# Final layer norm moved from the tensor engine to accumulating activations on ScalarE and two fused VectorE passes

A Trainium2 kernel in raw Bass, reviewed for correctness before it was run.

## The reference

~~~python
import jax, jax.numpy as jnp
from jax import lax
import numpy as np
D_MODEL = 1024
BATCH = 1
SEQ = 1024
DEPTH = 1
ML_WIDTH = D_MODEL // 2
ML_HEADS = 4
ML_HEAD_DIM = ML_WIDTH // ML_HEADS
ML_CHUNK = 128
G_WIDTH = D_MODEL // 4
G_HEADS = 4
G_HEAD_DIM = G_WIDTH // G_HEADS
G_CHUNK = 128
C_WIDTH = D_MODEL // 4
C_GROUPS = 4
CONV_WIDTH = 31
MIX_WIDTH = ML_WIDTH + G_WIDTH + C_WIDTH
P_IN = 4 * ML_WIDTH + 2 * ML_HEADS + 2 * G_WIDTH + 2 * C_WIDTH
N_EXPERTS = 16
N_GROUPS = 4
EXPERTS_PER_GROUP = N_EXPERTS // N_GROUPS
TOP_K = 2
D_EXPERT = D_MODEL // 2
DEEPNORM_ALPHA = (2.0 * DEPTH) ** 0.25
DEEPNORM_BETA = (8.0 * DEPTH) ** -0.25
LN_EPS = 1e-5
kernel_name = "hybrid_mlstm_gmlp_conv_groupmoe_deepnorm"
def layer_norm(x, w, b, eps=LN_EPS):
    xf = x.astype(jnp.float32)
    mu = xf.mean(-1, keepdims=True)
    var = jnp.square(xf - mu).mean(-1, keepdims=True)
    return ((xf - mu) * lax.rsqrt(var + eps) * w.astype(jnp.float32) + b.astype(jnp.float32)).astype(x.dtype)
def mlstm_chunkwise(q, k, v, i_pre, f_pre):
    B_, S_, H_, Dh = q.shape
    L = ML_CHUNK
    NC = S_ // L
    f32 = jnp.float32
    def chunks(t):
        return t.astype(f32).reshape(B_, NC, L, H_, -1).transpose(0, 3, 1, 2, 4)
    q_c = chunks(q)
    k_c = chunks(k) * (Dh ** -0.5)
    v_c = chunks(v)
    logi = i_pre.astype(f32).reshape(B_, NC, L, H_).transpose(0, 3, 1, 2)
    logf = jax.nn.log_sigmoid(f_pre.astype(f32)).reshape(B_, NC, L, H_).transpose(0, 3, 1, 2)
    b = jnp.cumsum(logf, axis=-1)
    g = b[..., -1]
    a = g[..., None] - b + logi
    def step(carry, xs):
        C, n, m = carry
        k_j, v_j, a_j, g_j = xs
        m_new = jnp.maximum(g_j + m, a_j.max(-1))
        w = jnp.exp(a_j - m_new[..., None])
        decay = jnp.exp(g_j + m - m_new)
        C_new = decay[..., None, None] * C + jnp.einsum('bhl,bhld,bhle->bhde', w, k_j, v_j)
        n_new = decay[..., None] * n + jnp.einsum('bhl,bhld->bhd', w, k_j)
        return (C_new, n_new, m_new), (C, n, m)
    init = (jnp.zeros((B_, H_, Dh, Dh), f32), jnp.zeros((B_, H_, Dh), f32), jnp.zeros((B_, H_), f32))
    xs = (jnp.moveaxis(k_c, 2, 0), jnp.moveaxis(v_c, 2, 0), jnp.moveaxis(a, 2, 0), jnp.moveaxis(g, 2, 0))
    _, (C_prev, n_prev, m_prev) = lax.scan(step, init, xs)
    C_prev = jnp.moveaxis(C_prev, 0, 2)
    n_prev = jnp.moveaxis(n_prev, 0, 2)
    m_prev = jnp.moveaxis(m_prev, 0, 2)
    causal = jnp.tril(jnp.ones((L, L), bool))
    log_d = jnp.where(causal, b[..., :, None] - b[..., None, :] + logi[..., None, :], -jnp.inf)
    log_inter = b + m_prev[..., None]
    m_row = jnp.maximum(log_inter, log_d.max(-1))
    p = jnp.einsum('bhcld,bhcsd->bhcls', q_c, k_c) * jnp.exp(log_d - m_row[..., None])
    w_inter = jnp.exp(log_inter - m_row)
    num = jnp.einsum('bhcls,bhcsd->bhcld', p, v_c) + w_inter[..., None] * jnp.einsum('bhcld,bhcde->bhcle', q_c, C_prev)
    den = p.sum(-1) + w_inter * jnp.einsum('bhcld,bhcd->bhcl', q_c, n_prev)
    h = num / jnp.maximum(jnp.abs(den), jnp.exp(-m_row))[..., None]
    return h.transpose(0, 2, 3, 1, 4).reshape(B_, S_, H_ * Dh)
def mixer(x, w_in, b_in, mlstm_norm_w, gmlp_norm_w, gmlp_norm_b, gmlp_ws, gmlp_bs,
          conv_w, conv_b, conv_norm_w, conv_norm_b, w_out):
    B_, S_, _ = x.shape
    proj = x @ w_in + b_in
    sizes = (ML_WIDTH,) * 4 + (ML_HEADS,) * 2 + (G_WIDTH,) * 2 + (C_WIDTH,) * 2
    q, k, v, o, i_pre, f_pre, gu, gv, ca, cb = jnp.split(proj, np.cumsum(sizes)[:-1].tolist(), axis=-1)
    heads = lambda t: t.reshape(B_, S_, ML_HEADS, ML_HEAD_DIM)
    h = mlstm_chunkwise(heads(q), heads(k), heads(v), i_pre, f_pre)
    hh = h.reshape(B_, S_, ML_HEADS, ML_HEAD_DIM)
    mu = hh.mean(-1, keepdims=True)
    var = jnp.square(hh - mu).mean(-1, keepdims=True)
    hh = ((hh - mu) * lax.rsqrt(var + 1e-6)).reshape(B_, S_, ML_WIDTH) * mlstm_norm_w.astype(jnp.float32)
    h_a = (jax.nn.sigmoid(o.astype(jnp.float32)) * hh).astype(x.dtype)
    u = jax.nn.gelu(gu)
    z = layer_norm(jax.nn.gelu(gv), gmlp_norm_w, gmlp_norm_b)
    z = z.reshape(B_, S_ // G_CHUNK, G_CHUNK, G_HEADS, G_HEAD_DIM)
    ws = gmlp_ws * jnp.tril(jnp.ones((G_CHUNK, G_CHUNK), gmlp_ws.dtype))
    z = jnp.einsum('hts,bcshd->bcthd', ws, z) + gmlp_bs.T[:, :, None]
    h_b = u * z.reshape(B_, S_, G_WIDTH)
    c = ca * jax.nn.sigmoid(cb)
    c = lax.conv_general_dilated(c, conv_w[:, None, :], window_strides=(1,),
                                 padding=[(CONV_WIDTH - 1, 0)],
                                 dimension_numbers=('NWC', 'WIO', 'NWC'),
                                 feature_group_count=C_WIDTH) + conv_b
    h_c = jax.nn.silu(layer_norm(c, conv_norm_w, conv_norm_b))
    return jnp.concatenate([h_a, h_b, h_c], axis=-1) @ w_out
def moe(x, router_w, router_b, w_gate, w_up, w_down):
    B_, S_, D_ = x.shape
    xt = x.reshape(B_ * S_, D_)
    s = jax.nn.sigmoid(xt.astype(jnp.float32) @ router_w.astype(jnp.float32))
    sel = s + router_b.astype(jnp.float32)
    gscore = lax.top_k(sel.reshape(-1, N_GROUPS, EXPERTS_PER_GROUP), 2)[0].sum(-1)
    gidx = jnp.argmax(gscore, axis=-1)
    in_group = (jnp.arange(N_EXPERTS) // EXPERTS_PER_GROUP)[None, :] == gidx[:, None]
    _, eidx = lax.top_k(jnp.where(in_group, sel, -jnp.inf), TOP_K)
    gate = jnp.take_along_axis(s, eidx, axis=1)
    gate = gate / gate.sum(-1, keepdims=True)
    combine = (jax.nn.one_hot(eidx, N_EXPERTS, dtype=jnp.float32) * gate[..., None]).sum(1).astype(x.dtype)
    out = jnp.zeros_like(xt)
    for e in range(N_EXPERTS):
        hid = jax.nn.silu(xt @ w_gate[e]) * (xt @ w_up[e])
        out = out + combine[:, e:e + 1] * (hid @ w_down[e])
    return out.reshape(B_, S_, D_)
def setup_inputs(seed: int = 0) -> dict:
    key = jax.random.key(seed)
    ks = jax.random.split(key, 24)
    f32 = jnp.float32
    nrm = lambda k, shape, scale: jax.random.normal(k, shape, f32) * scale
    L = DEPTH
    x = nrm(ks[0], (BATCH, SEQ, D_MODEL), 1.0)
    v_lo = 2 * ML_WIDTH
    w_in = nrm(ks[1], (L, D_MODEL, P_IN), D_MODEL ** -0.5)
    w_in = w_in.at[:, :, v_lo:v_lo + ML_WIDTH].multiply(DEEPNORM_BETA)
    f_lo = 4 * ML_WIDTH + ML_HEADS
    b_in = nrm(ks[2], (L, P_IN), 0.02).at[:, f_lo:f_lo + ML_HEADS].add(jnp.linspace(3.0, 6.0, ML_HEADS))
    mlstm_norm_w = 1.0 + nrm(ks[3], (L, ML_WIDTH), 0.02)
    gmlp_norm_w = 1.0 + nrm(ks[4], (L, G_WIDTH), 0.02)
    gmlp_norm_b = nrm(ks[5], (L, G_WIDTH), 0.02)
    gmlp_ws = nrm(ks[6], (L, G_HEADS, G_CHUNK, G_CHUNK), G_CHUNK ** -0.5)
    gmlp_bs = 1.0 + nrm(ks[7], (L, G_HEADS, G_CHUNK), 0.02)
    conv_w = nrm(ks[8], (L, CONV_WIDTH, C_WIDTH), CONV_WIDTH ** -0.5)
    conv_b = nrm(ks[9], (L, C_WIDTH), 0.02)
    conv_norm_w = 1.0 + nrm(ks[10], (L, C_WIDTH), 0.02)
    conv_norm_b = nrm(ks[11], (L, C_WIDTH), 0.02)
    w_out = nrm(ks[12], (L, MIX_WIDTH, D_MODEL), MIX_WIDTH ** -0.5 * DEEPNORM_BETA)
    ln1_w = 1.0 + nrm(ks[13], (L, D_MODEL), 0.02)
    ln1_b = nrm(ks[14], (L, D_MODEL), 0.02)
    router_w = nrm(ks[15], (D_MODEL, N_EXPERTS), D_MODEL ** -0.5)
    router_b = nrm(ks[16], (N_EXPERTS,), 0.01)
    w_gate = nrm(ks[17], (L, N_EXPERTS, D_MODEL, D_EXPERT), D_MODEL ** -0.5)
    w_up = nrm(ks[18], (L, N_EXPERTS, D_MODEL, D_EXPERT), D_MODEL ** -0.5)
    w_down = nrm(ks[19], (L, N_EXPERTS, D_EXPERT, D_MODEL), D_EXPERT ** -0.5 * DEEPNORM_BETA)
    ln2_w = 1.0 + nrm(ks[20], (L, D_MODEL), 0.02)
    ln2_b = nrm(ks[21], (L, D_MODEL), 0.02)
    return {"x": x, "w_in": w_in, "b_in": b_in, "mlstm_norm_w": mlstm_norm_w,
            "gmlp_norm_w": gmlp_norm_w, "gmlp_norm_b": gmlp_norm_b, "gmlp_ws": gmlp_ws, "gmlp_bs": gmlp_bs,
            "conv_w": conv_w, "conv_b": conv_b, "conv_norm_w": conv_norm_w, "conv_norm_b": conv_norm_b,
            "w_out": w_out, "ln1_w": ln1_w, "ln1_b": ln1_b, "router_w": router_w, "router_b": router_b,
            "w_gate": w_gate, "w_up": w_up, "w_down": w_down, "ln2_w": ln2_w, "ln2_b": ln2_b}
def reference(x, w_in, b_in, mlstm_norm_w, gmlp_norm_w, gmlp_norm_b, gmlp_ws, gmlp_bs,
              conv_w, conv_b, conv_norm_w, conv_norm_b, w_out, ln1_w, ln1_b, router_w, router_b,
              w_gate, w_up, w_down, ln2_w, ln2_b):
    for l in range(DEPTH):
        y = mixer(x, w_in[l], b_in[l], mlstm_norm_w[l], gmlp_norm_w[l], gmlp_norm_b[l], gmlp_ws[l], gmlp_bs[l],
                  conv_w[l], conv_b[l], conv_norm_w[l], conv_norm_b[l], w_out[l])
        x = layer_norm(DEEPNORM_ALPHA * x + y, ln1_w[l], ln1_b[l])
        y = moe(x, router_w, router_b, w_gate[l], w_up[l], w_down[l])
        x = layer_norm(DEEPNORM_ALPHA * x + y, ln2_w[l], ln2_b[l])
    return x
_drawn_inputs = setup_inputs
def setup_inputs(seed=0):
    import zlib
    import numpy as np
    out = dict(_drawn_inputs(seed))
    spreads = {}
    factors = {'mlstm_norm_w': 4.084,
     'gmlp_norm_w': 8.0,
     'gmlp_norm_b': 5.277,
     'gmlp_bs': 8.0,
     'conv_b': 2.928,
     'conv_norm_w': 4.363,
     'conv_norm_b': 4.345,
     'ln2_w': 2.952,
     'ln2_b': 2.749}
    for name, (base, spread) in spreads.items():
        noise = np.random.default_rng([zlib.crc32(name.encode()), seed]).standard_normal(out[name].shape)
        drawn = base * np.exp(spread * noise) if base else spread * noise
        out[name] = __import__('jax').numpy.asarray(drawn.astype(out[name].dtype))
    for name, factor in factors.items():
        out[name] = (out[name] * factor).astype(out[name].dtype)
    return out
~~~

## The kernel before

This version passed the check below.

Parts that the change does not touch are left out, as marked.

~~~python
from contextlib import ExitStack
import concourse.bass as bass
import numpy as np
from concourse import mybir
F32 = mybir.dt.float32
F32R = mybir.dt.float32r
I32 = mybir.dt.int32
BF16 = mybir.dt.bfloat16
ALU = mybir.AluOpType
AF = mybir.ActivationFunctionType
AX = mybir.AxisListType
P = 128
D = 1024
SEQ = 1024
KC = D // P
T = SEQ // P
HEADS = 4
DH = 128
MLW = HEADS * DH
GW = 256
GHD = GW // HEADS
CW = 256
TAPS = 31
NE = 16
NG = 4
EG = NE // NG
DE = 512
FC = DE // P
ALPHA = 2.0 ** 0.25
LN_EPS = 1e-5
ML_EPS = 1e-6
KSCALE = DH ** -0.5
NEG = -1.0e30
TILES_MAX = (2 * SEQ + NE * (P - 1)) // P
SMALL = 1160
UNITS = 12
C_Q, C_K, C_V, C_O, C_GATE = 0, MLW, 2 * MLW, 3 * MLW, 4 * MLW
C_GU = C_GATE + 2 * HEADS
C_GV = C_GU + GW
C_CA = C_GV + GW
GROUPS = [(C_GATE, 2 * HEADS + GW), (C_GV, GW), (C_CA, 2 * CW), (C_Q, MLW), (C_K, MLW), (C_V, MLW), (C_O, MLW)]
JOBS = 8
DH2 = DE // 2
PASSES = ((0, 0), (1, 0), (0, 1))
PRIMED = 1
ADDED = 32
class Chunk:
    def __init__(self, c, n, r):
        self.c, self.n, self.r, self.b = c, n, r, n % 2
    def plus(self, d):
        n = self.n + d
        return Chunk(self.c + d, n, self.r + (n // 2 - self.n // 2))
def chunk_steps(eng, step, own=None):
    def settled(c, n, r):
        if own:
# ... lines 56 to 68 left out
class Links:
    def __init__(self, eng, sem, name):
# ... lines 71 to 73 left out
        self.base = 0
    def done(self, ins):
        self.n += 1
        ins.then_inc(self.sem, 1)
        return self.base + self.n
    def link(self, ins):
        self.eng.wait_ge(self.sem, self.done(ins))
    def settle(self):
        if self.n:
# ... lines 83 to 85 left out
def hybrid_kernel(nc, x, w_in, b_in, mlstm_norm_w, gmlp_norm_w, gmlp_norm_b, gmlp_ws, gmlp_bs,
# ... lines 87 to 89 left out
    with ctx:
        def sb(name, shape, dt=F32):
            return ctx.enter_context(nc.sbuf_tensor(name, shape, dt))
        def sem(name):
            return ctx.enter_context(nc.semaphore(name))
        def dram(name, shape, dt=F32):
            return nc.dram_tensor(name, shape, dt, kind="Internal").ap()
# ... lines 97 to 112 left out
        WR = sb("split_weights", [P, 24576], F32R)
        XR = sb("split_rows", [P, 2, KC, P], F32R)
        HR = sb("split_hidden", [P, 2, FC, P], F32R)
# ... lines 116 to 127 left out
        NF = 9130
# ... lines 129 to 157 left out
        NC_ = T * HEADS
# ... lines 159 to 219 left out
        C = at("b", HEADS, DH + 1)
# ... lines 221 to 263 left out
        psum = ctx.enter_context(nc.psum_tensor("banks", [P, 8, 512], F32))
# ... lines 265 to 279 left out
        SMALL_LOADS = len(small_loads)
# ... lines 281 to 285 left out
        proj_done, proj_read = sem("projected"), sem("projection_read")
        act_done = sem("projection_activated")
        og_ready = sem("output_gate_ready")
        ev_out = [sem(f"spill{i}_stored") for i in range(4)]
        dve_own, act_own = sem("dve_own"), sem("act_own")
        ws_ready, ws_read = sem("ws_transposed"), sem("ws_copied")
        gv_stats, gv_rstd, z_ready, z_mixed, hb_ready, hb_out = (
            sem(n) for n in ("gv_stats", "gv_rstd", "z_ready", "z_mixed", "hb_ready", "hb_stored"))
        g_ln, g_logf, g_sums, g_u, g_uT, g_cm, g_back, g_m, g_bc, g_w, g_we, g_wk, g_nmT, g_nm, nm_out = (
            sem(n) for n in ("gate_log", "logf_ready", "gate_sums", "gate_u", "gate_u_transposed",
                             "cummax_ready", "cummax_back", "m_ready", "m_broadcast", "gate_args", "gate_weights",
                             "state_weights", "negM_transposed", "negM_rows", "negM_stored"))
        xT_free = sem("x_rows_used")
        cv_sum, cv_mid, cv_sq, cv_var, cv_rstd, cv_norm, cv_done = (
            sem(n) for n in ("conv_sums", "conv_centred", "conv_squares", "conv_variance", "conv_rstd",
                             "conv_normed", "conv_branch_done"))
        kq_in, v_in, nm_in, og_hb_in, x_in = (
            [sem(f"{n}_loaded{b}") for b in range(2)] for n in ("kq", "v", "negM", "gate_hb", "x"))
        fin_std = sem("ln2_deviation")
        y_summed, taps_done = sem("out_projection_summed"), sem("taps_done")
        ones_col = sem("value_ones_column")
        kT_ps, kT_sb, nm_masked, e_sb, st_ps, pt_sb, ii_ps, inter_sb, num_sb, vw_sb, state_ps, c_sb = (
            sem(n) for n in ("k_transposed", "kT_copied", "negM_masked", "decays_ready", "scores_ready",
                             "weighted_scores_ready", "numerators_ready", "inter_scaled", "numerators_summed",
                             "weighted_v_ready", "state_products_ready", "state_updated"))
        h_stats, h_std, ha_ready, hT_ps, xr_hi, xr_lo, y_half = (
            sem(n) for n in ("head_stats", "head_deviation", "ha_ready", "h_transposed", "h_hi", "h_lo", "out_projected"))
        r_stats, r_std, x1_ready, x1_out, x1T_ps, x1T_sb, lg_ps, lg_read = (
            sem(n) for n in ("ln1_stats", "ln1_deviation", "x1_ready", "x1_stored", "x1_transposed", "x1T_copied",
                             "logits_ready", "logits_read"))
        x1_half, x1T_half_ps, x1T_half = (sem(n) for n in ("last_x1_half_ready", "last_x1_half_transposed", "last_x1T_half_copied"))
        ln1_in = sem("ln1_rows_loaded")
        rt_exp, dispatch_ready, rank_ps, hot_ready, tok_ps, tok_ready = (
            sem(n) for n in ("router_exp", "dispatch_ready", "ranks_ready", "one_hots_ready", "tokens_summed", "tokens_ready"))
        xw_hi, xw_lo, xw_used = sem("expert_hi"), sem("expert_lo"), sem("expert_units_used")
        idx_ready, xe_in, xeT_ps, xe_hi, xe_lo = (
            sem(n) for n in ("tile_tokens_ready", "rows_gathered", "rows_transposed", "rows_hi", "rows_lo"))
        rows_filled = sem("unused_rows_filled")
        first_hot_ready, first_ps, first_tok_ready, first_T, first_hi, first_lo, ntiles_ready = (
            sem(n) for n in ("first_one_hots_ready", "first_tokens_summed", "first_tokens_ready", "first_half_transposed",
                             "first_half_hi", "first_half_lo", "tile_counts_ready"))
        gates_ready, gates_out, gate_idx_ready, gate_in, sum_index_ready, out_idx_ready, acc_done = (
            sem(n) for n in ("gates_ready", "gates_stored", "gate_tokens_ready", "gates_gathered", "sum_index_ready",
                             "tile_sums_ready", "sums_complete"))
        gate_ps, up_ps, sil_sb, hid_sb, hidT_ps, hr_hi, hr_lo, y_ps, y_sb, y_out = (
            sem(n) for n in ("gate_ready", "up_ready", "silu_ready", "hidden_ready", "hidden_transposed", "hidden_hi",
                             "hidden_lo", "down_ready", "down_copied", "down_stored"))
        fin_stats, bias_ready, fin_diag, fin_ps, out_ready, stored = (
            sem(n) for n in ("ln2_stats", "bias_parts_ready", "ln2_scales_ready", "result_summed", "result_ready", "stored"))
        block = ctx.enter_context(nc.Block())
        waits_passed = sem("waits_passed")
        def wait_apart(eng, signal, count):
            eng.wait_ge(signal, count)
            eng.sem_inc(waits_passed, 1)
        def staged_unit(n):
            return stage[:, staged_slot(n), :]
        def staged_slot(n):
            return 8 + n if n < 4 else n % 8
        def staged_count(n):
            return 16 * (1 if n < 4 else n // 8 + (1 if n % 8 < 4 else 2))
        up_bank, hidT_bank = (1, 7), (6, 0)
        WORD = T ** (NE // 2) - 1
        WOUT_SLOT = (0, 1, 2, 3, 8, 9, 10, 11)
        BEFORE = [staged_count(n) // 16 for n in (32, 33, 34, 35, 20, 21, 22, 23)] + [2] * 4
        O_BANK = (2, 3, 4, 2, 3, 4, 6, 7)
        def unit_source(e, u):
            if u < 8:
# ... lines 353 to 361 left out
        def wait_unit_used(eng, u, e, g):
            if u % 4 == 3:
                eng.wait_ge((gate_ps, up_ps, y_ps)[u // 4], (2 * g + 2) if u // 4 == 1 else (g + 1))
            else:
                eng.wait_ge(xw_used, e * 9 + (u // 4) * 3 + u % 4 + 1)
        def each_tile(eng, regs, body, own=None):
            g_reg, low, high = (eng.alloc_register(f"{regs}_{n}") for n in ("tile", "counts", "later_counts"))
            eng.reg_mov(g_reg, 0)
# ... lines 370 to 394 left out
        def load_unit(sp, e, u):
            sp.dma_start(unit_slot(u), unit_source(e, u)).then_inc(st_full[u], 16)
        def sp_experts(sp):
            sp.wait_ge(lg_ps, PRIMED + T)
            sp.wait_ge(x1_out, PRIMED + 32 * T)
            for u in range(8, UNITS):
                load_unit(sp, 0, u)
            sp.wait_ge(gates_ready, 1)
            sp.dma_start(gate_dram[P:P + SEQ, :].rearrange("(t p) e -> p t e", p=P), rt[:, 2]).then_inc(gates_out, 16)
            with sp.Fori(1, NE) as i:
                e = sp.snap(i, min_val=1, max_val=NE - 1)
                for u in range(UNITS):
                    sp.wait_ge(xw_lo, UNITS * (e - 1) + u + 1)
                    load_unit(sp, e, u)
            sp.wait_ge(xw_lo, UNITS * NE)
            sp.wait_ge(acc_done, 1)
            for t in range(T):
                sp.dma_start(final(t), acc_dram[P + t * P:P + (t + 1) * P, :]).then_inc(st_full[t], 16)
            for t in range(T):
                sp.wait_ge(out_ready, t + 1)
                sp.dma_start(out_tiles[t], final(t)).then_inc(stored, 16)
            sp.wait_ge(stored, 16 * T)
        def final(t):
            return arena[:, t * D:(t + 1) * D]
        bias_rows = whole[0:3, 0:D]
        bias_part = [arena[0:3, 8192 + i * 512:8192 + (i + 1) * 512].bitcast(BF16) for i in range(3)]
        bias_rest = arena[0:3, 9728:9728 + D]
        bias_sum = arena[0:3, 9728 + D:9728 + 2 * D]
        scales = [sil[:, i * P:(i + 1) * P] for i in range(2)]
        def pool_experts(pool, own):
            def gather(j):
                pool.wait_ge(xe_in, 16 * j)
                pool.tensor_copy(tok1, tok[:, bass.ds(j, 1)]).then_inc(idx_ready, 1)
                pool.wait_ge(xeT_ps, j)
                wait_apart(pool, idx_ready, j)
                pool.indirect_dma_start(out=xe, out_offset=None, in_=x1_dram,
                                        in_offset=bass.IndirectOffsetOnAxis(ap=tok1, axis=0)).then_inc(xe_in, 16)
            def gather_gates(j, first=False):
                if not first:
                    pool.wait_ge(gate_in, 16 * j)
                pool.tensor_copy(tok_gate, tok[:, bass.ds(j, 1)]).then_inc(gate_idx_ready, 1)
                wait_apart(pool, gate_idx_ready, j + 1)
                pool.indirect_dma_start(out=gate_rows, out_offset=None, in_=gate_dram,
                                        in_offset=bass.IndirectOffsetOnAxis(ap=tok_gate, axis=0)).then_inc(gate_in, 16)
            def add_rows(g):
                pool.wait_ge(y_out, ADDED + 16 * g)
                pool.tensor_copy(tok_out, tok_sums[:, bass.ds(g, 1)]).then_inc(out_idx_ready, 1)
                pool.wait_ge(y_sb, PRIMED + g + 1)
                wait_apart(pool, out_idx_ready, g + 1)
                pool.indirect_dma_start(out=acc_dram, out_offset=bass.IndirectOffsetOnAxis(ap=tok_out, axis=0), in_=ys,
                                        in_offset=None, compute_op=ALU.add).then_inc(y_out, 16)
            def body(e, g, last, more):
                if more or not last:
# ... lines 448 to 460 left out
            for i, src in enumerate((ln2_w[0], ln2_b[0])):
                pool.dma_start(ln2[:, i, :], src.partition_broadcast(P)).then_inc(y_out, 16)
            pool.wait_ge(sum_index_ready, 1)
            pool.wait_ge(ntiles_ready, 1)
# ... lines 465 to 469 left out
        def pe_experts(pe):
# ... lines 471 to 524 left out
                            last = pe.matmul(bank(2 + half), HR[:, hx, f, :], wd[:, hw, f, half * 512:half * 512 + 512],
                                             start=(f == 0 and i == 0), stop=(f == FC - 1 and i == 2))
                    if last_tile and f < FC - 1:
                        last.then_inc(xw_used, 1)
                last.then_inc(y_ps, 1)
            pe.wait_ge(xe_in, 16)
            for k in range(KC):
                last = pe.transpose(psum[:, 4 + k // 4, (k % 4) * P:(k % 4 + 1) * P], xe[:, k:D:KC], ident[:, :])
                if k == KC // 2 - 1:
                    last.then_inc(first_T, 1)
            last.then_inc(xeT_ps, 1)
            pe.wait_ge(hot_ready, 1)
            for i in range(2 * T):
                last = pe.matmul(bank(2)[:, 0:64], hot_lo[:, i, :], hot_hi[:, i, :], start=(i == 0), stop=(i == 2 * T - 1))
            last.then_inc(tok_ps, 1)
            pe.wait_ge(ntiles_ready, 1)
            pe.wait_ge(xw_lo, 4)
            each_tile(pe, "pe", body)
            pe.wait_ge(bias_ready, 1)
            for t in range(T):
                if t >= 3:
                    pe.wait_ge(out_ready, t - 2)
                for half in range(2):
                    pe.matmul(bank(2 * (t % 3) + half), ones_bf[0:3, :], bias_rows[:, half * 512:half * 512 + 512], start=True, stop=False)
                pe.wait_ge(fin_diag, t + 1)
                for half in range(2):
                    last = pe.matmul(bank(2 * (t % 3) + half), scales[t % 2], final(t)[:, half * 512:half * 512 + 512], start=False, stop=True)
                last.then_inc(fin_ps, 1)
        def expert_hi(act, e, u, before):
            act.wait_ge(st_full[u], (e + (BEFORE[u] + 1)) * 16)
            if before:
                wait_unit_used(act, u, *before)
            act.activation(unit_split(u, 0), unit_slot(u), AF.Copy).then_inc(xw_hi, 1)
        def expert_lo(dve, e, u, count):
            dve.wait_ge(xw_hi, count)
            dve.tensor_tensor(unit_split(u, 1), unit_slot(u), unit_split(u, 0).bitcast(F32), ALU.subtract).then_inc(xw_lo, 1)
        def act_experts(act, own):
            def split_hi(e, u, before):
                expert_hi(act, e, u, before)
            act.wait_ge(lg_read, PRIMED + T)
            act.activation(rt[:, 0], logits, AF.Exp, scale=-1.0).then_inc(rt_exp, 1)
            for u in range(4, UNITS):
                split_hi(0, u, None)
            def rows_hi(j):
                act.wait_ge(xeT_ps, j + 1)
                act.activation(XR[:, 0], psum[:, 4:6, :].rearrange("p a (k n) -> p (a k) n", n=P), AF.Copy).then_inc(xe_hi, 1)
            for half, transposed, signal in ((0, first_T, first_hi), (1, xeT_ps, xe_hi)):
                act.wait_ge(transposed, 1)
                act.activation(XR[:, 0, half * 4:half * 4 + 4, :], bank(4 + half).rearrange("p (k n) -> p k n", n=P), AF.Copy).then_inc(signal, 1)
            def hidden_hi(g, a):
                act.wait_ge(hidT_ps, 2 * g + a + 1)
                act.activation(HR[:, 0, 2 * a:2 * a + 2], bank(hidT_bank[a])[:, 0:DH2].rearrange("p (f n) -> p f n", f=2), AF.Copy).then_inc(hr_hi, 1)
            def body(e, g, last_tile, more):
                def split(*units):
# ... lines 579 to 581 left out
                act.wait_ge(gate_ps, g + 1)
                act.activation(sil, bank(0), AF.Silu).then_inc(sil_sb, 1)
                split(0, 1)
                hidden_hi(g, 0)
                split(2)
                hidden_hi(g, 1)
                split(3)
                act.wait_ge(up_ps, 2 * g + 2)
                rows_hi(g + 1)
                split(4, 5, 6, 7)
                act.wait_ge(y_ps, g + 1)
                act.wait_ge(y_out, ADDED + g * 16)
                act.wait_ge(gate_in, g * 16 + 16)
                act.activation(ys, psum[:, 2:4, :].rearrange("p a n -> p (a n)"), AF.Copy,
                               scale=gate_rows[:, bass.ds(e, 1)]).then_inc(y_sb, 1)
                split(8, 9, 10, 11)
            act.wait_ge(ntiles_ready, 1)
            each_tile(act, "act", body, own)
            def result(t):
                act.wait_ge(fin_ps, t + 1)
                act.activation(final(t), psum[:, 2 * (t % 3):2 * (t % 3) + 2, :].rearrange("p a n -> p (a n)"), AF.Copy).then_inc(out_ready, 1)
            for t in range(T):
                act.wait_ge(fin_stats, t + 1)
                act.activation(rs_f[:, t:t + 1], mv_f[:, t, 1:2], AF.Sqrt, bias=LN_EPS / ALPHA ** 2).then_inc(fin_std, 1)
                if t > 0:
                    result(t - 1)
            result(T - 1)
        def dve_experts(dve, own):
            def rtv(i):
                return rt[:, i]
            def grp(v):
                return v.rearrange("p t (g e) -> p (t g) e", g=NG)
            def over(v, n):
                return v.unsqueeze(2).to_broadcast([P, T, n])
            dve.wait_ge(rt_exp, 1)
            dve.wait_ge(small_in, 16 * SMALL_LOADS)
            own.link(dve.tensor_scalar(rtv(0), rtv(0), 1.0, None, ALU.add))
            own.link(dve.reciprocal(rtv(0), rtv(0)))
            own.link(dve.tensor_tensor(rtv(1), rtv(0), rb.unsqueeze(1).to_broadcast([P, T, NE]), ALU.add))
            v = grp(rtv(1))
            dve.tensor_tensor(pairs[:, :, 0:3], v[:, :, 0:3], v[:, :, 1:4], ALU.add)
            dve.tensor_tensor(pairs[:, :, 3:5], v[:, :, 0:2], v[:, :, 2:4], ALU.add)
            own.link(dve.tensor_tensor(pairs[:, :, 5:6], v[:, :, 0:1], v[:, :, 3:4], ALU.add))
            own.link(dve.tensor_reduce(gsc.rearrange("p t g -> p (t g)"), pairs, AX.X, ALU.max))
            def first_max(dst, src, desc, n):
# ... lines 627 to 657 left out
            own.link(dve.reciprocal(mx, mx))
            dve.scalar_tensor_tensor(rtv(2), rtv(2), 1.0 / ALPHA, over(mx, NE), ALU.mult, ALU.mult).then_inc(gates_ready, 1)
            own.link(dve.tensor_tensor(more_than, cnt[:, 0:1, :].rearrange("p a e -> p (a e)").unsqueeze(2).to_broadcast([P, NE, T - 1]),
                                       i_thr.unsqueeze(1).to_broadcast([P, NE, T - 1]), ALU.is_gt))
# ... lines 662 to 685 left out
            for half, copied, signal in ((0, first_hi, first_lo), (1, xe_hi, xe_lo)):
                dve.wait_ge(copied, 1)
                dve.tensor_tensor(XR[:, 1, half * 4:half * 4 + 4, :], bank(4 + half).rearrange("p (k n) -> p k n", n=P),
                                  XR[:, 0, half * 4:half * 4 + 4, :].bitcast(F32), ALU.subtract).then_inc(signal, 1)
            dve.wait_ge(tok_ps, 1)
            own.link(dve.tensor_copy(tok_sum, bank(2)[:, 0:64]))
# ... lines 692 to 697 left out
            def rows_lo(j):
                dve.wait_ge(xe_hi, j + 1)
                dve.tensor_tensor(XR[:, 1], psum[:, 4:6, :].rearrange("p a (k n) -> p (a k) n", n=P), XR[:, 0].bitcast(F32),
                                  ALU.subtract).then_inc(xe_lo, 1)
            for u in range(4, UNITS):
                split_lo(0, u)
            dve.wait_ge(ntiles_ready, 1)
            def hidden(g, a):
                half = slice(a * DH2, (a + 1) * DH2)
                dve.wait_ge(up_ps, 2 * g + a + 1)
                dve.wait_ge(sil_sb, g + 1)
                dve.tensor_tensor(hid[:, half], sil[:, half], bank(up_bank[a])[:, 0:DH2], ALU.mult).then_inc(hid_sb, 1)
            def hidden_lo(g, a):
                dve.wait_ge(hr_hi, 2 * g + a + 1)
                dve.tensor_tensor(HR[:, 1, 2 * a:2 * a + 2], bank(hidT_bank[a])[:, 0:DH2].rearrange("p (f n) -> p f n", f=2),
                                  HR[:, 0, 2 * a:2 * a + 2].bitcast(F32), ALU.subtract).then_inc(hr_lo, 1)
            def body(e, g, last_tile, more):
                def split(*units):
                    if last_tile and more:
                        for u in units:
                            split_lo(e + 1, u)
                hidden(g, 0)
                split(0)
                hidden_lo(g, 0)
                hidden(g, 1)
                split(1)
                hidden_lo(g, 1)
                split(2, 3)
                rows_lo(g + 1)
                split(4, 5, 6, 7, 8, 9, 10, 11)
            each_tile(dve, "dve", body, own)
            dve.wait_ge(y_out, ADDED)
            b, b_rest = ln2[0:3, 1, :], bias_rest
            own.link(dve.tensor_copy(bias_part[0], b))
            own.link(dve.tensor_tensor(b_rest, b, bias_part[0], ALU.subtract))
            own.link(dve.tensor_copy(bias_part[1], b_rest))
            own.link(dve.tensor_tensor(b_rest, b_rest, bias_part[1], ALU.subtract))
            own.link(dve.tensor_copy(bias_part[2], b_rest))
            own.link(dve.tensor_scalar(bias_sum, bias_part[0], ident[0:3, 0:1], None, ALU.mult))
            own.link(dve.scalar_tensor_tensor(bias_sum, bias_part[1], ident[0:3, 1:2], bias_sum, ALU.mult, ALU.add))
            dve.scalar_tensor_tensor(bias_rows, bias_part[2], ident[0:3, 2:3], bias_sum, ALU.mult, ALU.add).then_inc(bias_ready, 1)
            for t in range(T):
                dve.wait_ge(st_full[t], 16 * (BEFORE[t] + NE + 1))
                for i in range(2):
                    last = dve.bn_stats(st_c[:, i, :], final(t)[:, i * 512:(i + 1) * 512])
                wait_apart(dve, dve_own, own.done(last))
                dve.bn_aggr(mv_f[:, t, :], st_c).then_inc(fin_stats, 1)
                dve.wait_ge(fin_stats, t + 1)
                own.link(dve.scalar_tensor_tensor(final(t), final(t), mv_f[:, t, 0:1], ln2[:, 0, :], ALU.subtract, ALU.mult))
                r = rs_f[:, t:t + 1]
                dve.wait_ge(fin_std, t + 1)
                own.link(dve.reciprocal(r, r))
                if t >= 2:
                    dve.wait_ge(fin_ps, t - 1)
                dve.tensor_scalar(scales[t % 2], ident[:, :], r, None, ALU.mult).then_inc(fin_diag, 1)
        @block.sync
        def _(sp):
            def load_x_tile(t):
                sp.dma_start(stage[:, t, :], x_tiles[t]).then_inc(st_full[t], 16)
            load_x_tile(0)
            n = 0
            for c0, width in GROUPS:
                for u in range(4):
                    if 4 <= n < 12:
                        sp.wait_ge(xt_ready, n % 8 + 1)
                    elif n >= 12:
                        sp.wait_ge(w_lo, n - 8 + 1)
                    sp.dma_start(staged_unit(n)[:, 0:2 * width].rearrange("p (k n) -> p k n", k=2),
                                 win_v[:, 2 * u:2 * u + 2, c0:c0 + width]).then_inc(st_full[staged_slot(n)], 16)
                    n += 1
                if n == 4:
                    for t in range(1, T):
                        load_x_tile(t)
            def load_wout(ks):
                for k in ks:
                    sp.dma_start(stage[:, WOUT_SLOT[k], :], wout_v[k]).then_inc(st_full[WOUT_SLOT[k]], 16)
            sp.wait_ge(w_lo, n)
            load_wout(range(4))
# ... lines 776 to 922 left out
        def _(pe):
            pe.wait_ge(made, 2)
            def transpose_x(t):
                pe.wait_ge(st_full[t], 16)
                if t >= 2:
                    pe.wait_ge(xt_lo, t - 1)
# ... lines 929 to 931 left out
                last.then_inc(xt_ready, 1)
            def group(g, width, features, turn=0, first=False, jobs=range(JOBS)):
                for j in jobs:
                    if not (first and j < 4):
# ... lines 936 to 960 left out
            pe.wait_ge(small_in, 16 * SMALL_LOADS)
            pe.transpose(bank(5)[:, 0:80], packed, ident[0:80, 0:80]).then_inc(ws_ready, 1)
            group(1, GROUPS[1][1], False)
            pe.wait_ge(g_logf, 1)
            pe.matmul(bank(5)[:, 0:NC_], tri[:, :], gt[:, 2, :], start=True, stop=True)
            pe.matmul(bank(5)[:, NC_:2 * NC_], ones[:, :], gt[:, 2, :], start=True, stop=True).then_inc(g_sums, 1)
            group(2, GROUPS[2][1], True, turn=2)
            pe.wait_ge(g_u, 1)
            pe.transpose(bank(5)[0:NC_, 128:256], uS, ident[:, :])
            pe.transpose(bank(5)[0:NC_, 256:384], gt[:, 6, :], ident[:, :]).then_inc(g_uT, 1)
            group(3, GROUPS[3][1], True)
            pe.wait_ge(g_cm, 1)
            pe.transpose(bank(5)[:, 384:384 + NC_], gT[0:NC_, 0, :], ident[0:NC_, 0:NC_])
            pe.transpose(bank(5)[0:1, 448:448 + NC_], gT[0:NC_, 1, 0:1], ident[0:NC_, 0:NC_]).then_inc(g_back, 1)
            pe.wait_ge(z_ready, 1)
            pe.wait_ge(ws_read, 1)
            for h in range(HEADS - 1):
                pe.matmul(bank((4, 6, 7)[h]), wsT[:, h, :], gvs[:, :, h * GHD:(h + 1) * GHD], start=True, stop=True).then_inc(z_mixed, 1)
            group(4, GROUPS[4][1], False)
            pe.wait_ge(hb_ready, 1)
            pe.matmul(bank(4), wsT[:, HEADS - 1, :], gvs[:, :, (HEADS - 1) * GHD:HEADS * GHD], start=True, stop=True).then_inc(z_mixed, 1)
            pe.wait_ge(g_m, 1)
            pe.matmul(bank(5)[:, 64:64 + 2 * NC_], ones[0:1, :], grow[0:1, 1:3, :], start=True, stop=True).then_inc(g_bc, 1)
            group(5, GROUPS[5][1], False)
            def gate_product(j, ks=range(KC)):
# ... lines 986 to 1000 left out
            pe.wait_ge(g_w, 1)
            pe.transpose(bank(5)[0:NC_, 0:P], gt[:, 0, :], ident[:, :]).then_inc(g_nmT, 1)
            def channel_sums(src, signal):
                for half in range(2):
# ... lines 1005 to 1149 left out
        def _(act):
            own = Links(act, act_own, "act_links")
            def x_hi(t):
                act.wait_ge(xt_ready, t + 1)
                b = 4 + 2 * (t % 2)
                act.activation(xT[:, 0, :, t * P:(t + 1) * P], psum[:, b:b + 2, :].rearrange("p a (k n) -> p (a k) n", n=P),
                               AF.Copy).then_inc(xt_hi, 1)
            def split_hi(g, u):
                n, width = 4 * g + u, GROUPS[g][1]
                act.wait_ge(st_full[staged_slot(n)], staged_count(n))
                if g and u < 3:
                    act.wait_ge(w_free, 3 * (g - 1) + u + 1)
                elif g:
                    act.wait_ge(proj_done, JOBS * g)
                act.activation(wc[:, 0, 2 * u:2 * u + 2, 0:width],
                               staged_unit(n)[:, 0:2 * width].rearrange("p (k n) -> p k n", k=2), AF.Copy).then_inc(w_hi, 1)
            act.dma_start(*first_bias).then_inc(bias_in, 16)
            x_hi(0)
# ... lines 1168 to 1170 left out
            for g in range(2):
# ... lines 1172 to 1179 left out
                if g == 0:
                    own.link(act.activation(gt[:, 0, :].rearrange("p (t h) -> p t h", t=T), gates[:, :, HEADS:2 * HEADS], AF.Abs))
                    own.link(act.activation(gt[:, 0, :], gt[:, 0, :], AF.Exp, scale=-1.0))
                    act.activation(gt[:, 1, :], gt[:, 0, :], AF.Ln, bias=1.0).then_inc(g_ln, 1)
            for j in range(4):
                act.wait_ge(proj_read, 2 * JOBS + j + 1)
# ... lines 1186 to 1188 left out
            own.link(act.activation(rs_a, mv_a[:, :, 1], AF.Ln, bias=LN_EPS))
            act.activation(rs_a, rs_a, AF.Exp, scale=-0.5).then_inc(gv_rstd, 1)
            for u in range(4):
                split_hi(3, u)
# ... lines 1193 to 1201 left out
            act.wait_ge(g_nmT, 1)
            act.activation(gT[0:NC_, 2, :], bank(5)[0:NC_, 0:P], AF.Copy).then_inc(g_nm, 1)
            def copy_kT(ch):
                act.wait_ge(kT_ps, ch.c + 1)
                act.activation(kT, bank(0).rearrange("p (h n) -> p h n", h=HEADS), AF.Copy).then_inc(kT_sb, 1)
            for j in range(1, 4):
                output_gate(j)
# ... lines 1209 to 1215 left out
            own.link(act.activation(cv[:, 0, :], psum[:, 6:8, :].rearrange("p a n -> p (a n)"), AF.Ln, scale=1.0 / CW, bias=LN_EPS))
            act.activation(cv[:, 0, :], cv[:, 0, :], AF.Exp, scale=-0.5).then_inc(cv_rstd, 1)
            def split_wout(ks):
                for k in ks:
                    s = WOUT_SLOT[k]
                    act.wait_ge(st_full[s], 16 * BEFORE[s])
                    if k < KC - 1:
                        act.wait_ge(xT_free, k + 1)
                    else:
                        act.wait_ge(proj_done, JOBS * 7)
                    act.activation(wo[:, 0, k, :], stage[:, s, :], AF.Copy).then_inc(w_hi, 1)
            def decays(ch):
                act.wait_ge(nm_masked, ch.c + 1)
# ... lines 1229 to 1241 left out
            def deviation(dst, var, eps, stats, count, signal):
                act.wait_ge(stats, count)
                act.activation(dst, var, AF.Sqrt, bias=eps).then_inc(signal, 1)
            def copy_x1T(ch):
                if ch.n == T - 1:
                    act.wait_ge(x1T_half_ps, 1)
                    act.wait_ge(lg_ps, PRIMED + ch.c)
                    act.activation(x1T[:, 0:512], bank(2), AF.Copy).then_inc(x1T_half, 1)
                    act.wait_ge(x1T_ps, PRIMED + ch.c + 1)
                    act.activation(x1T[:, 512:D], bank(3), AF.Copy).then_inc(x1T_sb, 1)
                    return
                act.wait_ge(x1T_ps, PRIMED + ch.c + 1)
                act.wait_ge(lg_ps, PRIMED + ch.c)
                act.activation(x1T, psum[:, 2:4, :].rearrange("p a n -> p (a n)"), AF.Copy).then_inc(x1T_sb, 1)
            def split_h(ch):
                hi = XRb[ch.b][:, 0]
# ... lines 1258 to 1261 left out
                act.activation(hi[:, 4:6, :], bank(1)[:, 0:256].rearrange("p (h n) -> p h n", h=2), AF.Copy)
                act.activation(hi[:, 6:8, :], acc[:, :, bass.ds(ch.c * P, P)], AF.Copy).then_inc(xr_hi, 1)
            def step(ch):
                n = ch.n
# ... lines 1266 to 1308 left out
        def _(dve):
            own = Links(dve, dve_own, "dve_links")
            own.link(dve.memset(gT[:, 2, :], 0.0))
            def x_lo(t):
                dve.wait_ge(xt_hi, t + 1)
                b = 4 + 2 * (t % 2)
                dve.tensor_tensor(xT[:, 1, :, t * P:(t + 1) * P], psum[:, b:b + 2, :].rearrange("p a (k n) -> p (a k) n", n=P),
                                  xT[:, 0, :, t * P:(t + 1) * P].bitcast(F32), ALU.subtract).then_inc(xt_lo, 1)
            def split_lo(g, u):
                n, width = 4 * g + u, GROUPS[g][1]
                dve.wait_ge(w_hi, n + 1)
                dve.tensor_tensor(wc[:, 1, 2 * u:2 * u + 2, 0:width],
                                  staged_unit(n)[:, 0:2 * width].rearrange("p (k n) -> p k n", k=2),
                                  wc[:, 0, 2 * u:2 * u + 2, 0:width].bitcast(F32), ALU.subtract).then_inc(w_lo, 1)
            x_lo(0)
            for u in range(4):
# ... lines 1325 to 1332 left out
            for g in range(2):
                for t in range(T):
# ... lines 1335 to 1348 left out
                    if g == 1 and t == 3:
                        dve.wait_ge(g_ln, 1)
                        dve.scalar_tensor_tensor(tab(2), f_pre, 0.0, tab(1), ALU.min, ALU.subtract).then_inc(g_logf, 1)
                if g == 0:
                    dve.wait_ge(small_in, 16 * SMALL_LOADS)
# ... lines 1354 to 1423 left out
            def gate_args():
# ... lines 1425 to 1431 left out
                dve.scalar_tensor_tensor(w4[:, 3, :], gt[:, 3, :], -1.0, gt[:, 7, :], ALU.mult, ALU.subtract)
                dve.tensor_scalar(gt[:, 0, :], gt[:, 7, :], -1.0, None, ALU.mult).then_inc(g_w, 1)
            def weigh_og(j):
                s = j % 4
                dve.wait_ge(act_done, 2 * T + 4 + j + 1)
                dve.tensor_tensor(ev[:, s, :], ev[:, s, :], mlw, ALU.mult).then_inc(og_ready, 1)
            def split_wout(ks):
                for k in ks:
                    dve.wait_ge(w_hi, 28 + k + 1)
                    dve.tensor_tensor(wo[:, 1, k, :], stage[:, WOUT_SLOT[k], :], wo[:, 0, k, :].bitcast(F32), ALU.subtract).then_inc(w_lo, 1)
            def weigh_scores(ch):
                v = nm[ch.b]
# ... lines 1444 to 1459 left out
            def divide(ch):
# ... lines 1461 to 1468 left out
                for h in range(HEADS):
                    last = dve.bn_stats(st_b[:, h, :], ha[:, h, :])
                wait_apart(dve, dve_own, own.done(last))
                for h in range(HEADS):
                    last = dve.bn_aggr(mv_b[:, h, :], st_b[:, h, :])
# ... lines 1474 to 1485 left out
            for g in range(3, 7):
                for j in range(JOBS):
# ... lines 1488 to 1496 left out
                    elif g == 3:
                        dve.tensor_scalar(ev[:, s % 4, :], bank(j % 4), bq_fm[:, j // 2:j // 2 + 1], None, ALU.add).then_inc(proj_read, 1)
                    else:
                        dve.tensor_tensor(ev[:, s % 4, :], bank(j % 4), b_tm[:, g - 2, :], ALU.add).then_inc(proj_read, 1)
# ... lines 1501 to 1629 left out
_INS = ["x", "w_in", "b_in", "mlstm_norm_w", "gmlp_norm_w", "gmlp_norm_b", "gmlp_ws", "gmlp_bs", "conv_w", "conv_b",
        "conv_norm_w", "conv_norm_b", "w_out", "ln1_w", "ln1_b", "router_w", "router_b", "w_gate", "w_up", "w_down",
        "ln2_w", "ln2_b"]
def kernel(**inputs):
# ... lines 1634 to 1637 left out
    for name in _INS:
        a = np.ascontiguousarray(inputs[name])
        arrays[f"in_{name}"] = a
        args.append(nc.dram_tensor(f"in_{name}", a.shape, mybir.dt.from_np(a.dtype), kind="ExternalInput").ap())
    args.append(nc.dram_tensor("out_dram", (1, SEQ, D), F32, kind="ExternalOutput").ap())
# ... lines 1643 to 1646 left out
~~~

## The change

The closing layer norm no longer uses matmuls: the split bias rows, the diagonal scale matrices and the PSUM round trip are dropped. ScalarE now computes the negated mean with a scaled Copy and an accumulator output, then the sum of squared deviations with a biased Square, then the deviation with Sqrt. VectorE finishes each tile in place as (v − mean)·w, then ·1/std + b. The mean of tile i is issued before the squares of tile i−1, so that ScalarE need not wait out its own pipeline.

~~~diff
--- before.py
+++ after.py
@@ -300,9 +300,8 @@
             sem(n) for n in ("conv_sums", "conv_centred", "conv_squares", "conv_variance", "conv_rstd",
                              "conv_normed", "conv_branch_done"))
         kq_in, v_in, nm_in, og_hb_in, x_in = (
             [sem(f"{n}_loaded{b}") for b in range(2)] for n in ("kq", "v", "negM", "gate_hb", "x"))
-        fin_std = sem("ln2_deviation")
         y_summed, taps_done = sem("out_projection_summed"), sem("taps_done")
         ones_col = sem("value_ones_column")
         kT_ps, kT_sb, nm_masked, e_sb, st_ps, pt_sb, ii_ps, inter_sb, num_sb, vw_sb, state_ps, c_sb = (
             sem(n) for n in ("k_transposed", "kT_copied", "negM_masked", "decays_ready", "scores_ready",
@@ -329,10 +328,10 @@
                              "tile_sums_ready", "sums_complete"))
         gate_ps, up_ps, sil_sb, hid_sb, hidT_ps, hr_hi, hr_lo, y_ps, y_sb, y_out = (
             sem(n) for n in ("gate_ready", "up_ready", "silu_ready", "hidden_ready", "hidden_transposed", "hidden_hi",
                              "hidden_lo", "down_ready", "down_copied", "down_stored"))
-        fin_stats, bias_ready, fin_diag, fin_ps, out_ready, stored = (
-            sem(n) for n in ("ln2_stats", "bias_parts_ready", "ln2_scales_ready", "result_summed", "result_ready", "stored"))
+        fin_mean, fin_std, out_ready, stored = (
+            sem(n) for n in ("ln2_means", "ln2_deviations", "result_ready", "stored"))
         block = ctx.enter_context(nc.Block())
         waits_passed = sem("waits_passed")
         def wait_apart(eng, signal, count):
             eng.wait_ge(signal, count)
@@ -415,13 +414,9 @@
                 sp.dma_start(out_tiles[t], final(t)).then_inc(stored, 16)
             sp.wait_ge(stored, 16 * T)
         def final(t):
             return arena[:, t * D:(t + 1) * D]
-        bias_rows = whole[0:3, 0:D]
-        bias_part = [arena[0:3, 8192 + i * 512:8192 + (i + 1) * 512].bitcast(BF16) for i in range(3)]
-        bias_rest = arena[0:3, 9728:9728 + D]
-        bias_sum = arena[0:3, 9728 + D:9728 + 2 * D]
-        scales = [sil[:, i * P:(i + 1) * P] for i in range(2)]
+        terms = work[:, 3072:3072 + D]
         def pool_experts(pool, own):
             def gather(j):
                 pool.wait_ge(xe_in, 16 * j)
                 pool.tensor_copy(tok1, tok[:, bass.ds(j, 1)]).then_inc(idx_ready, 1)
@@ -539,18 +534,8 @@
             last.then_inc(tok_ps, 1)
             pe.wait_ge(ntiles_ready, 1)
             pe.wait_ge(xw_lo, 4)
             each_tile(pe, "pe", body)
-            pe.wait_ge(bias_ready, 1)
-            for t in range(T):
-                if t >= 3:
-                    pe.wait_ge(out_ready, t - 2)
-                for half in range(2):
-                    pe.matmul(bank(2 * (t % 3) + half), ones_bf[0:3, :], bias_rows[:, half * 512:half * 512 + 512], start=True, stop=False)
-                pe.wait_ge(fin_diag, t + 1)
-                for half in range(2):
-                    last = pe.matmul(bank(2 * (t % 3) + half), scales[t % 2], final(t)[:, half * 512:half * 512 + 512], start=False, stop=True)
-                last.then_inc(fin_ps, 1)
         def expert_hi(act, e, u, before):
             act.wait_ge(st_full[u], (e + (BEFORE[u] + 1)) * 16)
             if before:
                 wait_unit_used(act, u, *before)
@@ -596,17 +581,20 @@
                                scale=gate_rows[:, bass.ds(e, 1)]).then_inc(y_sb, 1)
                 split(8, 9, 10, 11)
             act.wait_ge(ntiles_ready, 1)
             each_tile(act, "act", body, own)
-            def result(t):
-                act.wait_ge(fin_ps, t + 1)
-                act.activation(final(t), psum[:, 2 * (t % 3):2 * (t % 3) + 2, :].rearrange("p a n -> p (a n)"), AF.Copy).then_inc(out_ready, 1)
-            for t in range(T):
-                act.wait_ge(fin_stats, t + 1)
-                act.activation(rs_f[:, t:t + 1], mv_f[:, t, 1:2], AF.Sqrt, bias=LN_EPS / ALPHA ** 2).then_inc(fin_std, 1)
-                if t > 0:
-                    result(t - 1)
-            result(T - 1)
+            def minus_mean(i):
+                act.wait_ge(st_full[i], 16 * (BEFORE[i] + NE + 1))
+                act.activation(terms, final(i), AF.Copy, scale=-1.0 / D, accum_out=mv_f[:, i, 0:1]).then_inc(fin_mean, 1)
+            def deviation_of_squares(i):
+                act.wait_ge(fin_mean, i + 1)
+                own.link(act.activation(terms, final(i), AF.Square, bias=mv_f[:, i, 0:1], accum_out=mv_f[:, i, 1:2]))
+                act.activation(rs_f[:, i:i + 1], mv_f[:, i, 1:2], AF.Sqrt, scale=1.0 / D, bias=LN_EPS / ALPHA ** 2).then_inc(fin_std, 1)
+            minus_mean(0)
+            for i in range(1, T):
+                minus_mean(i)
+                deviation_of_squares(i - 1)
+            deviation_of_squares(T - 1)
         def dve_experts(dve, own):
             def rtv(i):
                 return rt[:, i]
             def grp(v):
@@ -726,31 +714,14 @@
                 rows_lo(g + 1)
                 split(4, 5, 6, 7, 8, 9, 10, 11)
             each_tile(dve, "dve", body, own)
             dve.wait_ge(y_out, ADDED)
-            b, b_rest = ln2[0:3, 1, :], bias_rest
-            own.link(dve.tensor_copy(bias_part[0], b))
-            own.link(dve.tensor_tensor(b_rest, b, bias_part[0], ALU.subtract))
-            own.link(dve.tensor_copy(bias_part[1], b_rest))
-            own.link(dve.tensor_tensor(b_rest, b_rest, bias_part[1], ALU.subtract))
-            own.link(dve.tensor_copy(bias_part[2], b_rest))
-            own.link(dve.tensor_scalar(bias_sum, bias_part[0], ident[0:3, 0:1], None, ALU.mult))
-            own.link(dve.scalar_tensor_tensor(bias_sum, bias_part[1], ident[0:3, 1:2], bias_sum, ALU.mult, ALU.add))
-            dve.scalar_tensor_tensor(bias_rows, bias_part[2], ident[0:3, 2:3], bias_sum, ALU.mult, ALU.add).then_inc(bias_ready, 1)
-            for t in range(T):
-                dve.wait_ge(st_full[t], 16 * (BEFORE[t] + NE + 1))
-                for i in range(2):
-                    last = dve.bn_stats(st_c[:, i, :], final(t)[:, i * 512:(i + 1) * 512])
-                wait_apart(dve, dve_own, own.done(last))
-                dve.bn_aggr(mv_f[:, t, :], st_c).then_inc(fin_stats, 1)
-                dve.wait_ge(fin_stats, t + 1)
-                own.link(dve.scalar_tensor_tensor(final(t), final(t), mv_f[:, t, 0:1], ln2[:, 0, :], ALU.subtract, ALU.mult))
-                r = rs_f[:, t:t + 1]
-                dve.wait_ge(fin_std, t + 1)
+            for i in range(T):
+                v, r = final(i), rs_f[:, i:i + 1]
+                dve.wait_ge(fin_std, i + 1)
+                dve.scalar_tensor_tensor(v, v, mv_f[:, i, 0:1], ln2[:, 0, :], ALU.add, ALU.mult)
                 own.link(dve.reciprocal(r, r))
-                if t >= 2:
-                    dve.wait_ge(fin_ps, t - 1)
-                dve.tensor_scalar(scales[t % 2], ident[:, :], r, None, ALU.mult).then_inc(fin_diag, 1)
+                dve.scalar_tensor_tensor(v, v, r, ln2[:, 1, :], ALU.mult, ALU.add).then_inc(out_ready, 1)
         @block.sync
         def _(sp):
             def load_x_tile(t):
                 sp.dma_start(stage[:, t, :], x_tiles[t]).then_inc(st_full[t], 16)
~~~

## The check

The check is the build for the chip, then a run in the instruction-level simulator with its race detector on. The run must end, and the outputs must be finite and agree with the reference within bounds. The ways it can end:

A. it passes
B. a data race: two accesses to the same memory (SBUF, PSUM or DRAM) that nothing orders, a PSUM bank conflict among them
C. a semaphore race: a wait that different increments can meet, or an increment or clear that is not ordered with a wait and can change what the wait sees
D. deadlock or hang: instructions wait on each other for ever, whether the build finds the cycle, the simulator stops, or the run times out
E. NaN or inf turns up in an output or on the way
F. wrong values: finite, but they differ from the reference by more than the check allows
G. a read of memory that was never written or still holds another tile's data, or an access out of bounds
H. the build refuses the kernel: no space, an operand or instruction that the hardware rules do not allow, or a check of the builder such as low-precision accumulation
I. the chip stops the program with an error

## The review, before the run

**`terms` (least trusted).** `terms = work[:, 3072:3072+D]` is one scratch buffer written by every `minus_mean` and every Square.
- `minus_mean(0)` and `minus_mean(1)` have no wait between them that orders their writes. Square(i−1) waits only for `fin_mean >= i`, which does not cover `minus_mean(i)`, issued just before it.
- These are write-after-write pairs on one in-order queue, and no instruction reads `terms`. The dangerous same-engine case, per the Trainium skill's "VectorE: DVE Perf Modes", is a read after a write.
- The old code already relies on in-order completion within an engine: only the last `bn_stats` is signalled before `bn_aggr`. A detector that also demanded completion between same-engine writes would reject this buffer.
- The layout of `work` is not shown. Whatever the routing and expert phases kept there should be finished: ScalarE waits for `st_full[i]`, and SP issues those loads only after `xw_lo` reaches `UNITS * NE` and after `acc_done`. An overlap with `ln2`, which stays live to the end, would be fatal and cannot be excluded from the text shown.

**`final(i)`.** The DMA writes it. ScalarE waits for `16 * (BEFORE[i] + NE + 1)`, the count VectorE used before. Copy(i) and Square(i) read it. VectorE writes it only after `fin_std >= i+1`, raised by Sqrt(i), which follows both reads. VectorE's dropped `st_full` wait is covered transitively. The store waits for `out_ready >= t+1`, now raised by VectorE's second pass. Safe.

**`mv_f`.** Column 0 is written by the Copy's accumulator. Square reads it as bias after `fin_mean >= i+1`. With two means outstanding the increments still come in order, so a count of i+1 means tile i. Column 1 goes from Square to Sqrt through `own.link`. VectorE reads column 0 after `fin_std`. Later tiles use other bytes. Safe.

**`rs_f`.** Sqrt writes it, VectorE waits for `fin_std`, and the in-place reciprocal is linked before the second `scalar_tensor_tensor` reads `r`. Safe.

**In-place `v` on VectorE.** The first pass has no link of its own. The reciprocal issued behind it does, and its completion implies the earlier pass has completed. So the second pass reads finished data. Safe.

**`ln2`.** Both broadcast loads raise `y_out` by 16, and `dve.wait_ge(y_out, ADDED)` with 32 stays. Both rows were loaded on all 128 partitions, so reading `ln2[:, 1, :]` at full height is valid.

**Counts.** `fin_mean`, `fin_std` and `out_ready` each get 8 increments. The largest wait on each is 8. The shown uses of `fin_stats`, `bias_ready`, `fin_diag` and `fin_ps` are all removed. `fin_std` is redefined once, after its old definition is deleted. TensorE simply ends after its tile loop. There is no cycle: SP → ScalarE → VectorE → SP.

**`own` on ScalarE.** The same object was already passed to `each_tile(act, "act", body, own)`. VectorE uses its own link counter after the same loop, so the bookkeeping should hold.

**Operands.** Copy has an immediate scale, Square has a [P,1] bias pointer, and the Sqrt bias constant was already used. No PSUM is touched, so no bank conflict is possible. The Trainium skill's "ScalarE: Activation LUTs" allows an accumulator output beside scale and bias. It is taken to overwrite its destination; a build or simulator that added to old contents would spoil the mean.

**Numerics.** The accumulated Copy gives −mean. Square(x − mean), summed and scaled by 1/D plus eps/ALPHA², is the variance the old code used, because the gates carry 1/ALPHA. The two fused passes give ((v − mean)·w)/std + b, in fp32 throughout. The two-pass variance cannot go negative.

Chances: A 0.64, B 0.17, C 0.02, D 0.02, E 0.02, F 0.06, G 0.02, H 0.04, I 0.01.

Forecast: A.

## The result

The version failed with a data race.

~~~text
RaceCondition: Single-core race (core 0)
WRITE(work) without proper synchronization with prior op WRITE(work) which is Activation instruction #522, but this WRITE is only synchronized with Activation instructions through #521.
Prior Instruction I-4859 : ACT Activation wait:S[stage0_loaded]>=352 out=[dt.float32@work_set+3072:[[9130, 128], [1, 1024]], dt.float32@small_set+511:[[1160, 128], [1, 1]]] in=[dt.float32@arena_set:[[14400, 128], [1, 1024]], 0, -0.0009765625, 0] func=ActivationFunctionType.Copy  update:S[ln2_means]++1
Current Instruction I-4861 : ACT Activation wait:S[stage1_loaded]>=352 out=[dt.float32@work_set+3072:[[9130, 128], [1, 1024]], dt.float32@small_set+513:[[1160, 128], [1, 1]]] in=[dt.float32@arena_set+1024:[[14400, 128], [1, 1024]], 0, -0.0009765625, 0] func=ActivationFunctionType.Copy  update:S[ln2_means]++1
~~~

## The repair

A later version passed the same check. Against the failing version:

~~~diff
--- before.py
+++ after.py
@@ -409,19 +409,19 @@
             sp.wait_ge(acc_done, 1)
             for t in range(T):
                 sp.dma_start(final(t), acc_dram[P + t * P:P + (t + 1) * P, :]).then_inc(st_full[t], 16)
             for t in range(T):
                 sp.wait_ge(out_ready, t + 1)
                 sp.dma_start(out_tiles[t], final(t)).then_inc(stored, 16)
             sp.wait_ge(stored, 16 * T)
         def final(t):
             return arena[:, t * D:(t + 1) * D]
-        terms = work[:, 3072:3072 + D]
+        terms = [work[:, o:o + D] for o in (0, D, 3072)]
         def pool_experts(pool, own):
             def gather(j):
                 pool.wait_ge(xe_in, 16 * j)
                 pool.tensor_copy(tok1, tok[:, bass.ds(j, 1)]).then_inc(idx_ready, 1)
                 pool.wait_ge(xeT_ps, j)
                 wait_apart(pool, idx_ready, j)
                 pool.indirect_dma_start(out=xe, out_offset=None, in_=x1_dram,
                                         in_offset=bass.IndirectOffsetOnAxis(ap=tok1, axis=0)).then_inc(xe_in, 16)
             def gather_gates(j, first=False):
@@ -578,22 +578,22 @@
                 act.wait_ge(y_out, ADDED + g * 16)
                 act.wait_ge(gate_in, g * 16 + 16)
                 act.activation(ys, psum[:, 2:4, :].rearrange("p a n -> p (a n)"), AF.Copy,
                                scale=gate_rows[:, bass.ds(e, 1)]).then_inc(y_sb, 1)
                 split(8, 9, 10, 11)
             act.wait_ge(ntiles_ready, 1)
             each_tile(act, "act", body, own)
             def minus_mean(i):
                 act.wait_ge(st_full[i], 16 * (BEFORE[i] + NE + 1))
-                act.activation(terms, final(i), AF.Copy, scale=-1.0 / D, accum_out=mv_f[:, i, 0:1]).then_inc(fin_mean, 1)
+                act.activation(terms[i % 2], final(i), AF.Copy, scale=-1.0 / D, accum_out=mv_f[:, i, 0:1]).then_inc(fin_mean, 1)
             def deviation_of_squares(i):
                 act.wait_ge(fin_mean, i + 1)
-                own.link(act.activation(terms, final(i), AF.Square, bias=mv_f[:, i, 0:1], accum_out=mv_f[:, i, 1:2]))
+                own.link(act.activation(terms[2], final(i), AF.Square, bias=mv_f[:, i, 0:1], accum_out=mv_f[:, i, 1:2]))
                 act.activation(rs_f[:, i:i + 1], mv_f[:, i, 1:2], AF.Sqrt, scale=1.0 / D, bias=LN_EPS / ALPHA ** 2).then_inc(fin_std, 1)
             minus_mean(0)
             for i in range(1, T):
                 minus_mean(i)
                 deviation_of_squares(i - 1)
             deviation_of_squares(T - 1)
         def dve_experts(dve, own):
             def rtv(i):
                 return rt[:, i]
~~~

## Which parts matter

Each of these was run through the same check:

- only the part of the repair at lines 587 to 590 (from `act.activation(terms, final(i), AF.Copy, scale=-1.0 / D, accum_out=mv_`) of the failing version: was refused by the build ("AssertionError: activation partition size mismatch: AP[0] has 1024 partitions, AP[1] has 128 partitions /   line 1120, in hybrid_kernel: @block.scalar /   line 1278, in _: act_experts(act, own)")

## Why

**The fault.** `terms = work[:, 3072:3072 + D]` is one scratch area, and every `minus_mean` and every Square writes all of it. The issue order on ScalarE starts like this:

1. `minus_mean(0)` waits for `st_full[0]`, writes `terms` and raises `fin_mean`.
2. `minus_mean(1)` waits for `st_full[1]`, writes the same 1024 columns and raises `fin_mean`.
3. `deviation_of_squares(0)` waits for `fin_mean >= 1`, then its Square writes `terms`.

Between steps 1 and 2 the only wait is on a load semaphore, raised by DMA. It says nothing about whether the first Copy has finished. The detector does not accept issue order on ScalarE as ordering two writes to the same bytes.

**The message.** Both instructions name `work_set+3072` with 1024 elements. The prior one waits on `stage0_loaded` and reads `arena_set`. The current one waits on `stage1_loaded` and reads `arena_set+1024`. Those are tiles 0 and 1.

The threshold agrees. `BEFORE[0]` and `BEFORE[1]` are both 5, and 16 × (5 + 16 + 1) = 352. The accumulator outputs, `small_set+511` and `+513`, are separate columns of `mv_f`, so only the scratch collides. The prior write is Activation #522 and the known ordering ends at #521: exactly one completion is missing.

**More of the same.** Square(i−1) waits for `fin_mean >= i`. That covers `minus_mean(0)` to `minus_mean(i-1)`, but not `minus_mean(i)`, issued just before it. It also overwrites a scratch whose last write is not known to be complete. The run stopped at the first pair, so this second one was not reported.

**The repair.** It makes `terms` a list of three areas, uses `terms[i % 2]` for the Copy and `terms[2]` for the Square. Every remaining same-area pair then has a wait:

- Copy(i+1) and Copy(i−1) share an area. Between them, `deviation_of_squares(i-1)` waits for `fin_mean >= i`, by which Copy(i−1) is complete.
- Copy(i+1) and Copy(i) need no order between them, because they differ in area, as do Square(i−1) and Copy(i).
- Consecutive Squares share `terms[2]`. `own.link` on the first waits for it before the Sqrt, so the next finds it complete.

This removes the unordered overlapping writes themselves. It is not a mere silencing, and it keeps the early issue of the next mean.

**The part that was run.** Changing the uses alone was refused by the build. With `terms` still a single access pattern, `terms[i % 2]` selects a row, which matches "AP[0] has 1024 partitions, AP[1] has 128 partitions". That shows only that the uses need the list. The list alone was not run. Every line of the repair belongs to this one cure.

**Smaller forms, not run.** Two areas should be enough, with `terms[i % 2]` for the Square as well. When Square(i−1) starts, Copy(i−1) is complete, and its link settles it before Copy(i+1) reuses the area. Alternatively, a wait on `fin_mean` before each later Copy would order Copy against Copy, and Square(i−1) would then need to wait for Copy(i) too.

**Not settled.** Which instruction is #521 is not shown. That columns 0 to 2047 of `work` are free at this point rests on the repaired version passing, since the layout is left out.

## On a chip

Probably only the checker objects: no shown instruction reads `terms`, and the accumulators land in separate columns of `mv_f`, so the order of the scratch writes cannot reach an output. This rests on the code shown. The skill page "VectorE: DVE Perf Modes" reports stale data for same-engine reads after writes, but gives no measurement of a write after a write.

## The review in hindsight

The review put its finger on the right buffer and the right pair, and even wrote that a detector demanding completion between same-engine writes "would reject this buffer". It then chose A and gave B 0.17.

The step that went wrong is taking this as precedent: "The old code already relies on in-order completion within an engine: only the last `bn_stats` is signalled before `bn_aggr`." That precedent covers something else. The two `bn_stats` write different slices, `st_c[:, i, :]`, so within a tile they do not overwrite each other, and `wait_apart(dve, dve_own, own.done(last))` stands before the reader. It shows that waiting for a later instruction covers earlier ones on the engine. It does not show that overlapping accesses may go without a wait.

The same deleted loop gives no precedent for an unordered overwrite across tiles either. `st_c` is rewritten on the next tile only after `dve.wait_ge(fin_stats, t + 1)`, which proves that `bn_aggr` has completed. In the new code there is no such wait between `minus_mean(0)` and `minus_mean(1)`.

That no instruction reads `terms` bears on the values. It does not answer a write-write check.

The remaining checks of `final`, `mv_f`, `rs_f`, counts and numerics agree with the repaired version passing.

## What to carry to other kernels

When an instruction is kept only for its accumulator output, its discarded main output is still a write, and the race detector here checks it. If such instructions are issued ahead of one another on one engine, list each overlapping pair and find a wait that proves the earlier one complete; queue order, or the semaphore of a load that did not itself wait for the earlier instruction, does not count. Either add that wait, or rotate at least one scratch area more than there are earlier writers not yet known to be complete, and check each reuse of an area in the same way. Before citing old code as precedent, check that its writes really overlap and that no wait stands between them.
